# A change to a kernel

A Trainium2 kernel in Tile. Each change is traced through the code before it is run; then its result is given, and at the end why.

## The inputs

From the reference program:

~~~python
D_MODEL = 1024
BATCH = 1
SEQ = 1024
DEPTH = 2
PLE_DIM = 256
D_FF = 4 * D_MODEL
N_EVEN = (DEPTH + 1) // 2
N_ODD = DEPTH // 2
EPS = 1e-6
DIFF_DH = 64
DIFF_HEADS = D_MODEL // 256
DIFF_WIDTH = DIFF_HEADS * 2 * DIFF_DH
SWA_DH = 64
SWA_WIDTH = D_MODEL - DIFF_WIDTH
SWA_HEADS = SWA_WIDTH // SWA_DH
DILATED_CONFIGS = ((128, 1), (512, 4), (2048, 16))
Q_BLOCK = 128
SSM_GROUP_CH = 16
SSM_STATE = 64
SSM_WIDTH = D_MODEL // 2
SSM_GROUPS = SSM_WIDTH // SSM_GROUP_CH
CONV_WIDTH = D_MODEL - SSM_WIDTH
CONV_K = 3
EVEN_IN = 3 * DIFF_WIDTH + 3 * SWA_WIDTH
ODD_IN = SSM_WIDTH + 3 * CONV_WIDTH
kernel_name = 'hybrid_diffattn_dilated_s5_shortconv_trunk'
~~~

The reference program's inputs, by name, type and shape:

~~~text
x: float32 [1, 1024, 1024]
p: float32 [2, 1, 1024, 256]
norm_mix: float32 [2, 1024]
norm_mlp: float32 [2, 1024]
norm_ple: float32 [2, 1024]
w_mlp_in: float32 [2, 1024, 4096]
w_mlp_out: float32 [2, 4096, 1024]
w_ple_proj: float32 [2, 256, 1024]
w_ple_gate: float32 [2, 1024, 1024]
attn_w_in: float32 [1, 1024, 3072]
attn_w_out: float32 [1, 1024, 1024]
diff_lq1: float32 [1, 64]
diff_lk1: float32 [1, 64]
diff_lq2: float32 [1, 64]
diff_lk2: float32 [1, 64]
diff_sub_gain: float32 [1, 128]
rc_w_in: float32 [1, 1024, 2048]
rc_w_out: float32 [1, 1024, 1024]
ssm_lambda_re: float32 [1, 32, 64]
ssm_lambda_im: float32 [1, 32, 64]
ssm_log_dt: float32 [1, 32]
ssm_b_re: float32 [1, 32, 64, 16]
ssm_b_im: float32 [1, 32, 64, 16]
ssm_c_re: float32 [1, 32, 16, 64]
ssm_c_im: float32 [1, 32, 16, 64]
ssm_d: float32 [1, 32, 16]
ssm_w_glu: float32 [1, 512, 512]
conv_w: float32 [1, 3, 512]
norm_final: float32 [1024]
~~~

## The kernel

This version passes the check below. Parts that the changes do not touch are left out, as marked.

~~~python
# ... lines 1 to 3 stand in the diff
from concourse import mybir
from contextlib import ExitStack
F32 = mybir.dt.float32
F32R = mybir.dt.float32r
BF16 = mybir.dt.bfloat16
I32 = mybir.dt.int32
AF = mybir.ActivationFunctionType
ALU = mybir.AluOpType
PSUM = bass.MemoryType.PSUM
DRAM = bass.MemoryType.DRAM
LEFT, RIGHT = "left", "right"
P = 128
T = 1024
H = 512
D = 1024
KB = D // P
FB = 32
EPS = 1e-6
NEG = -1e30
class Weave:
# ... lines 24 to 27 left out
    def add(self, lane, wait, f):
        self.lanes.setdefault(lane, []).append((self.now + wait, f))
    def fill_one(self):
        c = next(self.fill, None)
        if c is None:
# ... lines 33 to 36 left out
    def drain(self, until):
        while not until():
            heads = sorted((l[0][0], n) for n, l in self.lanes.items() if l)
            due = heads and heads[0][0] <= self.now
            if (not due or self.filled < self.main) and self.fill_one():
                continue
            lane = heads[0][1]
            _, f = self.lanes[lane].pop(0)
# ... lines 45 to 51 left out
class Trunk:
    def __init__(self, tc, A):
        self.tc, self.nc, self.A = tc, tc.nc, A
        self.mx = None
        self.n_maps = 6
        self.post = self.chained = lambda *chain: None
        self.new = False
    def hi(self, out, in_, scale=1.0):
        self.nc.scalar.activation(out, in_, AF.Copy, scale=scale)
    def lo(self, out, full, hi):
        self.nc.vector.tensor_tensor(out, full, hi.bitcast(F32), ALU.subtract)
    def wtile(self, src, keep=None):
        raw = self.wp.tile([P, 1024], F32, tag="wr", bufs=2, name="wr")
        self.nc.sync.dma_start(raw, src)
        pool, n = (keep, KB - 3) if keep else (self.wp, 3)
        h = pool.tile([P, 1024], F32R, tag="wh", bufs=n, name="wh")
        l = pool.tile([P, 1024], F32R, tag="wl", bufs=n, name="wl")
        self.hi(h, raw)
# ... lines 70 to 77 stand in the diff
    def bank(self, w=H):
        pool = self.mp
        if self.mx is not None:
            pool = self.mp if self.bn % 8 < 2 else self.mx
            self.bn += 1
        t = pool.tile([P, 512], F32, tag="mm", name="mm")
        return t[:, :w]
    def rstd_split(self, acc, pool, width, tags, tags2=("z", "z", 4), bank=None):
        nc = self.nc
        ah = pool.tile([P, width], F32R, tag=tags[0], bufs=tags[2], name="rs_a")
        al = pool.tile([P, width], F32R, tag=tags[1], bufs=tags[2], name="rs_b")
        self.hi(ah, acc)
        self.lo(al, acc, ah)
        def sums(ps):
            nc.tensor.matmul(ps, self.ones, ah, start=True, stop=False)
            nc.tensor.matmul(ps, self.ones, al, start=False, stop=True)
        return self.rstd_of(sums, pool, width, tags2, bank or self.bank)
    def rstd_sum(self, accs, pool, width, tags, bank=None):
        def sums(ps):
            for a in accs:
                self.nc.tensor.matmul(ps, self.ones.bitcast(F32), a, start=a is accs[0], stop=a is accs[-1])
        return self.rstd_of(sums, pool, width, tags, bank or self.bank)
    def rstd_of(self, sums, pool, width, tags2, bank):
        nc = self.nc
        def fin(out, n_mean, eps, eng=nc.vector):
            ps = bank(width)
# ... lines 104 to 110 left out
            if eng is nc.vector:
# ... lines 112 to 118 left out
    def xsplit(self, h, g, xp):
        a = xp.tile([P, T], F32R, tag="xh", bufs=KB, name="xh")
        b = xp.tile([P, T], F32R, tag="xl", bufs=KB, name="xl")
        self.hi(a, h, scale=g)
        self.nc.vector.scalar_tensor_tensor(b, h, g, a.bitcast(F32), ALU.mult, ALU.subtract)
        return a, b
    def gain(self, i, k):
        return self.gains[:, i * KB + k : i * KB + k + 1]
    def run(self):
        tc, nc, A = self.tc, self.nc, self.A
        pool = tc.tile_pool
        with pool(name="w", bufs=1, side=LEFT) as self.wp, \
             pool(name="c", bufs=1, side=LEFT) as self.cp, \
             pool(name="dr", bufs=1, space=DRAM) as self.dp, \
             pool(name="mm0", bufs=2, space=PSUM) as self.mp, \
             tc.manual_schedule(engines={mybir.EngineType.PE}):
            self.log_exp()
            self.weng = nc.vector
            self.gains = self.cp.tile([P, 7 * KB], F32, name="gains")
            nc.sync.dma_start(self.gains, A["gains"])
            self.dram()
            nxt = ExitStack()
            xp = nxt.enter_context(pool(name="xs0", bufs=1, side=LEFT))
            for l in range(2):
                if l == 0:
                    self.attention(xp)
                with pool(name=f"md{l}", bufs=6, space=PSUM, reuse_waits="tile") as self.mx, ExitStack() as rs:
# ... lines 146 to 161 stand in the diff
                    if l == 0:
                        self.ple(l, xs, st, tp, xp)
                    else:
                        self.ple_last(xs, st, tp, xp)
                    self.mx = None
            nxt.close()
    def log_exp(self):
        self.tc.keep_in_program_order(self.nc.scalar.preload_act_table_set("natural_log_exp_and_others"))
    def consts(self):
        nc, A, cp = self.nc, self.A, self.cp
        self.ident = cp.tile([P, P], F32, name="ident")
        nc.sync.dma_start(self.ident, A["ident"])
        o = cp.tile([P, P], F32, name="o")
        nc.vector.memset(o, 1.0)
        self.ones = cp.tile([P, P], F32R, name="ones")
        self.hi(self.ones, o)
    def dram(self):
        dp = self.dp
        self.y_d = [[dp.tile([P, T], F32, name=f"y{k}{s}") for s in "hl"] for k in range(KB)]
# ... lines 181 to 186 stand in the diff
        ps = [self.bank() for _ in jobs]
        for k in kbs:
            for (w, xs, col, n), b in zip(jobs, ps):
                s = slice(n * H, n * H + H)
                wk = col(k)
                self.mm3(b, (wk[0], wk[1]), (xs[k][0][:, s], xs[k][1][:, s]), k == kbs[0], k == kbs[-1])
        return ps
    @staticmethod
    def cols(w):
        return lambda k: (w[0][:, k * P : k * P + P], w[1][:, k * P : k * P + P])
    def blocks(self, src, xs, count, kbs, out, lead=2, split=None, pre=()):
        m = 0
        while m < count:
            g = lead if m == 0 else 1
            ws = [pre[m + j] if m + j < len(pre) else self.wtile(src[m + j]) for j in range(g)]
            if m == 0 and split:
                jobs = [(w, self.cols(w), n, self.bank()) for w in ws for n in range(2)]
                for part in (kbs[:split], kbs[split:]):
                    for w, col, n, b in jobs:
                        s = slice(n * H, n * H + H)
                        for k in part:
                            self.mm3(b, col(k), (xs[k][0][:, s], xs[k][1][:, s]), k == kbs[0], k == kbs[-1])
                for j, (_, _, n, b) in enumerate(jobs):
                    out(j // 2, n, b)
                m += g
                continue
            jobs = [(w, xs, self.cols(w), n) for w in ws for n in range(2)]
# ... lines 214 to 216 left out
            else:
                for j, b in enumerate(self.chains(jobs, kbs)):
                    out(m + j // 2, j % 2, b)
            m += g
    def stats_new(self, acc, sq):
        return {"acc": None, "at": acc, "sq": sq}
    def stat_block(self, st, h):
        nc = self.nc
        if st["acc"] is None:
            st["acc"] = st["at"][0].tile([P, T], F32, tag=st["at"][1], bufs=st["at"][2], name="acc")
            nc.scalar.activation(st["acc"], h, AF.Square)
        else:
            sq = st["sq"][0].tile([P, T], F32, tag=st["sq"][1], bufs=st["sq"][2], name="sq")
            nc.scalar.activation(sq, h, AF.Square)
            nc.vector.tensor_tensor(st["acc"], st["acc"], sq, ALU.add)
    def rstd_full(self, st, rp, pool, n_z=4):
        r = rp.tile([P, T], F32, tag="rstd", bufs=1, name="rstd")
        hs = [slice(0, H), slice(H, T)]
        fs = [self.rstd_split(st["acc"][:, s], pool, H, ("z", "z", n_z), ("z", "z", n_z)) for s in hs]
        for f, s in zip(fs, hs):
            f(r[:, s], D, EPS)
        return r
    def y_load(self, xp, k):
        t = [xp.tile([P, T], F32R, tag=x, bufs=KB, name=x) for x in ("xh", "xl")]
# ... lines 241 to 243 left out
    def out_proj(self, l, xp, hp, xq, sp):
        nc, A = self.nc, self.A
        ws = []
        if l:
            ws = [self.wtile(A["w_out"][l * KB + j]) for j in range(3)]
            order = [4, 5, 6, 7, 0, 1, 2, 3]
        else:
            order = list(range(KB))
            self.ys = {}
        ys = self.ys
        for k in order:
            if k not in ys:
                self.y_load(xp, k)
        h, xs, st = {}, [], self.stats_new((sp, "acc", 1), (sp, "sq", 1) if l == 0 else (xp, "rstd", 1))
        def out(m, n, ps):
            if m not in h:
                h[m] = hp.tile([P, T], F32, tag="h", bufs=KB, name="h")
                nc.sync.dma_start(h[m], A["xT"][m] if l == 0 else self.h_d[m])
# ... lines 262 to 268 stand in the diff
    def mlp(self, l, h, xs, st, dp, hp, xq):
        nc, A = self.nc, self.A
        w1 = A["w_m1"][l * FB : (l + 1) * FB]
        nb = 5 if l == 0 else 6
        hid, nxs, nst, r = {}, [], self.stats_new((xq, "rstd", 1), (dp, "hl", nb)), []
        def up(fb, n, ps):
            if not r:
                if l:
                    self.log_exp()
                r.append(self.rstd_full(st, xq, dp))
                self.ss.close()
            s = slice(n * H, n * H + H)
            if fb not in hid:
                hid[fb] = [dp.tile([P, T], F32R, tag=x, bufs=nb, name=x) for x in ("hh", "hl")]
            z = dp.tile([P, H], F32, tag="z", bufs=4, name="z")
            nc.vector.tensor_tensor(z, ps, r[0][:, s], ALU.mult)
            nc.vector.scalar_tensor_tensor(z, z, 0.0, z, ALU.max, ALU.mult)
            self.hi(hid[fb][0][:, s], z)
            self.lo(hid[fb][1][:, s], z, hid[fb][0][:, s])
        def up_blocks(f0, f1, lead=1):
            self.blocks([w1[f] for f in range(f0, f1)], xs, f1 - f0, list(range(KB)), lambda m, n, ps: up(f0 + m, n, ps), lead)
        prep = self.s5_prep() if l == 0 else None
        up_blocks(0, 5, 2)
        for c in range(8):
            if prep:
                next(prep)
            for dp2 in range(4):
                w = self.wtile(A["w_m2"][(l * 8 + c) * 4 + dp2])
                for d in range(2):
                    m = 2 * dp2 + d
                    col = lambda k: tuple(w[j][:, (k - 4 * c) * 256 + d * P : (k - 4 * c) * 256 + d * P + P] for j in range(2))
                    for n in range(2):
                        s = slice(n * H, n * H + H)
                        ps = self.chains([(w, hid, col, n)], list(range(4 * c, 4 * c + 4)))[0]
                        nc.vector.tensor_tensor(h[m][:, s], ps, h[m][:, s], ALU.add)
                    if c == 7:
                        nc.sync.dma_start(self.h2_d[m], h[m])
                        nxs.append(self.xsplit(h[m], self.gain(3 * l + 2, m), xq))
                        self.stat_block(nst, h[m])
            for f in range(4 * c, 4 * c + 4):
                del hid[f]
            if c < 7:
                up_blocks(4 * c + 5, min(4 * c + 9, FB))
# ... lines 312 to 317 stand in the diff
        hn, nxs, st, ld, rs = {}, [], self.stats_new((xp, "rstd", 1), (tp, "sq", 1)), {}, []
        def out(m, n, ps):
            s = slice(n * H, n * H + H)
            if not rs:
                rs.append(self.rstd_full(st0, tp, tp))
            r = rs[0]
            if m not in ld:
                ld[m] = [tp.tile([P, T], F32, tag=x, bufs=n, name=x) for x, n in (("ho", 2), ("pp", 1))]
                nc.sync.dma_start(ld[m][0], self.h2_d[m])
                nc.sync.dma_start(ld[m][1], self.pp_d[l][m])
                hn[m] = tp.tile([P, T], F32, tag="hn", bufs=2, name="hn")
            z = tp.tile([P, H], F32, tag="z", bufs=4, name="z")
            nc.vector.tensor_tensor(z, ps, r[:, s], ALU.mult)
            nc.scalar.activation(z, z, AF.Sigmoid)
            nc.vector.tensor_tensor(z, z, ld[m][1][:, s], ALU.mult)
            ov = hn[m].rearrange("p (t c) -> p c t", t=8)[:, n * 64 : n * 64 + 64, :]
            v = lambda a: a.rearrange("p (c t) -> p c t", t=8)
            nc.vector.tensor_tensor(ov, v(z), v(ld[m][0][:, s]), ALU.add)
            if n:
                nc.sync.dma_start(self.h_d[m], hn[m])
                nxs.append(self.xsplit(hn[m], self.gain(3, m), xp))
                self.stat_block(st, hn[m])
        self.blocks(A["w_pg"][l * KB : (l + 1) * KB], xs, KB, list(range(KB)), out)
        self.st1, self.xs = st, nxs
    def ple_last(self, xs, st0, tp, wp):
        nc, A = self.nc, self.A
        ws, r, last, sq = {}, [], [], []
        he = tp.tile([P, KB * 256], F32, name="he", tag="he", bufs=1)
        def final(hn, acc, s, n):
# ... lines 347 to 350 left out
            else:
                self.log_exp()
# ... lines 353 to 360 left out
            for m in range(KB):
                nc.vector.scalar_tensor_tensor(hn[m], hn[m], self.gain(6, m), rf, ALU.mult, ALU.mult)
                nc.sync.dma_start(A["out"][m][:, s], hn[m])
        for t0, n in ((0, 512), (512, 256), (768, 256)):
            s = slice(t0, t0 + n)
            hn, acc = [], tp.tile([P, H], F32, tag="acc", bufs=2, name="acc")[:, :n]
            done, gate = {}, {}
            def products(m):
                if m not in ws:
                    ws[m] = self.wtile(A["w_pg"][KB + m], wp if m > 2 else None)
                done[m] = self.bank(n)
                for k in range(KB):
                    c = slice(k * P, k * P + P)
                    self.mm3(done[m], (ws[m][0][:, c], ws[m][1][:, c]), (xs[k][0][:, s], xs[k][1][:, s]), k == 0, k == KB - 1)
# ... lines 375 to 378 left out
            def add(m):
# ... lines 380 to 382 left out
                if m == 0:
                    nc.scalar.activation(acc, h, AF.Square)
                else:
                    sq.append(tp.tile([P, H], F32, tag="sq", bufs=3, name="sq")[:, :n])
                    nc.scalar.activation(sq[-1], h, AF.Square)
                    if t0 < 768 or m < KB - 3:
                        nc.vector.tensor_tensor(acc, acc, sq[-1], ALU.add)
                if t0 == 768 and m < 6:
                    nc.scalar.activation(h, h, AF.Copy, scale=self.gain(6, m))
                elif t0 == 768:
                    nc.gpsimd.tensor_scalar(h, h, self.gain(6, m), None, ALU.mult)
            pps = []
            for m in range(KB):
                pps.append(tp.tile([P, H], F32, tag="pp", bufs=3, name="pp")[:, :n])
                nc.sync.dma_start(pps[m], self.pp_d[1][m][:, s])
                if t0 < 768:
                    tag, w = ("hb", 256) if t0 else ("hn", H)
                    hn.append(tp.tile([P, w], F32, tag=tag, bufs=KB, name="hn")[:, :n])
                else:
                    hn.append(he[:, m * n : m * n + n])
                nc.sync.dma_start(hn[m], self.h2_d[m][:, s])
# ... lines 404 to 406 left out
                if not r:
                    r.append(self.rstd_full(st0, tp, tp))
                if m == 2 and last:
                    last.pop()()
# ... lines 411 to 414 left out
            last.append(lambda hn=hn, acc=acc, s=s, n=n: final(hn, acc, s, n))
        self.log_exp()
        last.pop()()
    def pexp(self, out, x, tmp):
        v = self.nc.vector
        n, f, p, i = tmp(), tmp(), tmp(), tmp(I32)
# ... lines 421 to 423 left out
        v.tensor_scalar(n, n, magic, None, ALU.subtract)
# ... lines 425 to 435 left out
    def sincos(self, so, co, x, tmp):
        v = self.nc.vector
        k, r, r2, s, c, q, e1, e2, e3 = [tmp() for _ in range(9)]
        magic = 12582912.0
        v.tensor_scalar(k, x, 0.6366197723675814, magic, ALU.mult, ALU.add)
        v.tensor_scalar(k, k, magic, None, ALU.subtract)
# ... lines 442 to 456 left out
        v.tensor_scalar(q, q, magic, None, ALU.subtract)
# ... lines 458 to 475 left out
    def s5_prep(self):
        nc, A, tc = self.nc, self.A, self.tc
        v = nc.vector
        G = 32
        with tc.tile_pool(name="prep", bufs=1, side=LEFT, reuse_waits="tile") as pr:
            cnt = [0]
            def keep(n, shape=(P, G), dt=F32):
                return pr.tile(list(shape), dt, name=n, tag=n, bufs=1)
            def tmp(dt=F32):
                return pr.tile([P, G], dt, name="tiny", tag="tiny", bufs=13)
# ... lines 486 to 493 left out
            self.pexp(dt, ld, tmp)
            x = tmp()
            v.tensor_tensor(x, lr, dt, ALU.mult)
            self.pexp(mag, x, tmp)
            x = tmp()
            v.tensor_tensor(x, li, dt, ALU.mult)
            self.sincos(sn, cs, x, tmp)
# ... lines 501 to 506 left out
            for n in (1, 2, 4):
# ... lines 508 to 514 left out
                v.tensor_tensor(dst[0], dst[0], v3(m), ALU.subtract)
# ... lines 516 to 519 left out
            for t in range(8):
                for j in range(2):
                    nc.scalar.copy(rv[j][:, t * G : (t + 1) * G], w(j, 7 - t))
            den, nr, cr, ci, y = tmp(), tmp(), keep("cr"), keep("ci"), tmp()
# ... lines 524 to 535 left out
            v.tensor_tensor(ci, ci, y, ALU.subtract)
# ... lines 537 to 542 left out
            for j in range(9):
                c2, s2, y = (tmp(), tmp(), tmp()) if j < 2 else (keep(f"rc{j}"), keep(f"rs{j}"), tmp())
# ... lines 545 to 547 left out
                v.tensor_tensor(c2, c2, y, ALU.subtract)
                v.scalar_tensor_tensor(s2, c, 2.0, s, ALU.mult, ALU.mult)
                rot.append((c2, s2))
# ... lines 551 to 568 left out
    def s5_quad(self, q, pr, pw, rv, cr, ci, rot, sgn, nsgn):
        nc, A = self.nc, self.A
# ... lines 571 to 575 left out
        raw = sm("bc")
# ... lines 577 to 590 left out
        def outer(out, tab, nt, X1, X2):
            m = big("om", nt * 64)
            sh = [P, 4, nt, 16]
# ... lines 594 to 606 left out
        ct, st = big("ct"), big("st")
        c3, s3 = [a.rearrange("p (g k) -> p g k", g=4) for a in (ct, st)]
        v.memset(c3[:, :, 0:1], 1.0)
        v.memset(s3[:, :, 0:1], 0.0)
        for j in range(7):
# ... lines 612 to 614 left out
            lo, hi = slice(0, n), slice(n, 2 * n)
# ... lines 616 to 646 left out
    def recurrent(self, xp):
        tc, nc, A = self.tc, self.nc, self.A
        with tc.tile_pool(name="rc", bufs=1, side=RIGHT, reuse_waits="tile") as self.ap:
# ... lines 650 to 668 left out
    def rc_run(self, xp):
        nc, A, ap = self.nc, self.A, self.ap
        v = nc.vector
        zt = lambda n="z": ap.tile([P, H], F32, name=n, tag="z", bufs=10)
# ... lines 673 to 683 left out
        def rt():
# ... lines 685 to 695 left out
        def uproj(sb, outer=False):
# ... lines 697 to 699 left out
            def mm(ps, t, k):
                c = slice((k % 4) * 256, (k % 4) * 256 + 256)
                s = slice(t * P, t * P + P)
                self.mm3(ps, (self.xs[k][0][:, s], self.xs[k][1][:, s]), (w[k // 4][0][:, c], w[k // 4][1][:, c]), k == 0, k == KB - 1)
            def out(ps, t):
                nc.scalar.activation(u4[:, :, t, :], ps.rearrange("p (g c) -> p g c", c=16), AF.Copy, scale=self.rT[:, t : t + 1])
# ... lines 706 to 780 left out
        for _ in uproj(0, True):
# ... lines 782 to 792 left out
        def quad(q):
# ... lines 794 to 808 left out
            def f_s():
# ... lines 810 to 815 left out
                S, t2 = zt("S"), zt("t2")
# ... lines 817 to 821 left out
                X = zt("X")
# ... lines 823 to 838 left out
            def f_y():
# ... lines 840 to 844 left out
                mm = nc.tensor.matmul
# ... lines 846 to 907 left out
        tc, nc, A = self.tc, self.nc, self.A
        with tc.tile_pool(name="at", bufs=1, side=RIGHT) as self.ap, \
# ... lines 910 to 916 left out
    def at_start(self, xp):
        nc, A, ap = self.nc, self.A, self.ap
        v = nc.vector
        w = {}
        self.xs = [[xp.tile([P, T], F32R, tag=t, bufs=KB, name=t) for t in ("xh", "xl")] for k in range(KB)]
        ps = {(x, n): (self.sp.tile([P, 512], F32, name="S", tag="S") if x == "k" else self.tp.tile([P, 512], F32, name="tp", tag="tp", bufs=2))
              for x in "kq" for n in range(2)}
        acc = [ap.tile([P, T], F32, name="acc", tag="p", bufs=self.n_maps) for _ in range(2)]
        both = [slice(0, H), slice(H, T)]
# ... lines 926 to 930 left out
        for k in range(KB):
            x = ap.tile([P, T], F32, name="x", tag=("k0", "k1", "p")[k % 3], bufs=(2, 2, self.n_maps)[k % 3])
            if k == 0:
                raw = self.wp.tile([P, 1024], F32, tag="wr", bufs=2, name="wr")
# ... lines 935 to 957 left out
        self.r0 = ap.tile([P, T], F32, name="rstd", tag="rstd", bufs=1)
# ... lines 959 to 962 left out
        banks = [lambda w: self.o_half(H), lambda w: self.sp.tile([P, 512], F32, name="S", tag="S")]
        rs = [self.rstd_sum([a[:, s] for a in acc], ap, H, ("z", "z", 4), b) for s, b in zip(both, banks)]
        for s, r in zip(both, rs):
            r(self.r0[:, s], D, EPS)
        for _ in range(8):
# ... lines 968 to 978 left out
    def ple_proj(self, l, m0, m1):
        nc, A, ap = self.nc, self.A, self.ap
        ps = []
        ms = range(m0, m1)
        w = {ms[0] // 4: self.wtile(A["w_pp"][2 * l + ms[0] // 4])}
        for k in range(2):
            raw = self.wp.tile([P, T], F32, tag="wr", bufs=2, name="praw")
# ... lines 986 to 1019 left out
        nc, A, cp = self.nc, self.A, self.cp
# ... lines 1021 to 1036 left out
    def qk_out(self, i, which, n, ps):
# ... lines 1038 to 1042 left out
        h = ap.tile([P, H], F32R, name="zh", tag="z", bufs=4)
        self.hi(h, z)
        l = ap.tile([P, H], F32R, name="zl", tag="z", bufs=4)
# ... lines 1046 to 1056 left out
        for j, (dst, a, b) in enumerate(out):
            c = j % 2
            me, ot = slice(64 * c, 64 * c + 64), slice(64 - 64 * c, 128 - 64 * c)
# ... lines 1060 to 1081 left out
        for tb in range(8):
# ... lines 1083 to 1098 left out
    def v_out(self, vc, tb, ps):
# ... lines 1100 to 1104 left out
        rt = self.rT0[:, tb : tb + 1]
# ... lines 1106 to 1109 left out
    def at_run(self, v0):
# ... lines 1111 to 1148 left out
        banks = {"S": [0.0] * 3, "tp": [0.0] * 2, "o": [0.0], "mm": [0.0] * 2}
        live, sdone = {}, {}
        def post(at, *chain):
            for e, n in chain:
                at = max(at + 0.13, free[e]) + (0.1 + n / 1200 if e == "a" else 0.07 + n / 960)
                free[e] = at
            return at
# ... lines 1156 to 1191 left out
            def f():
                cost = self.emit_s(u, live)
                t["maps"] += 1
                at = t["now"]
                for n in range(0, w, 512):
                    k = min(512, w - n)
                    at += 2 * k / 2400
                    e = post(at, ("d", k))
                    take("S", e)
                e = post(e, ("a", w))
                if i < 4 and c:
                    self.combine(u, live)
                    t["maps"] -= 1
                    e = post(e, ("d", 1), ("d", 1), ("d", w))
                if c or i >= 4:
                    sdone[st, c, qb] = e + 0.13
                if qb == 7 and c:
                    state["s"] = i + 1
                return cost
            return when, i, f
        def t_tasks(st, c):
            i, qp = st
            box = {}
            def mk_t(kp):
# ... lines 1216 to 1220 left out
                def f():
                    if kp == 0:
                        box["maps"] = [live.pop((i, c or 0, qb)) for qb in (2 * qp, 2 * qp + 1)]
                    u = self.trans(box["maps"], qp, kp)
                    wd = 384 if kp == qp else 512
                    at = urgent(t["now"] + 0.43, ("a", wd), ("d", wd)) + 0.13
                    take("tp", at)
                    t["th"] += 1
                    lanes["pv"].append(((lambda: max(at, banks["o"][0] if kp == 0 else 0.0)), i, mk_pv(kp, u)))
                    if kp == qp:
                        t["maps"] -= 2
                    return 0.43
                return when, i, f
            def mk_pv(kp, u):
                def f():
                    if kp == 0:
                        box["o"] = self.o_half()
                    self.pvu(i, c or 0, qp, kp, u, box["o"])
                    t["th"] -= 1
                    cost = 0.64 if i < 4 else 0.43
                    if kp == qp:
                        at = t["now"] + cost
                        if i < 4:
                            sq = self.out_a(st, box["o"], live)
                            e = urgent(at, ("a", 256), ("a", 256))
                            take("o", e)
                            add_u(e, i, sq)
                        else:
                            bc = self.out_b(st, c, box["o"], live)
                            e = urgent(at, ("a", 256), ("d", 256))
                            take("o", e)
                            if c:
                                add_u(e, i, bc)
                        if qp == 3 and c != 0:
                            state["pv"] = i
                    return cost
                return f
            return [mk_t(kp) for kp in range(qp + 1)]
        def add_u(e, i, f):
            def u():
                nxt = f()
                at = t["now"] + 0.25
                if nxt:
                    at = urgent(at, *[("d", 2)] * 3, ("a", 2), ("a", 2), *[("d", 2)] * 4)
                    add_u(at, i, nxt)
                else:
                    at = post(at, ("d", 256))
                    post(at, ("a", 256), ("d", 256))
                take("S", at)
                return 0.25
            lanes["u"].append(((lambda: max(e + 0.13, banks["S"][0])), i, u))
        for st in steps:
# ... lines 1273 to 1275 left out
        self.post = lambda *chain: post(t["now"], *chain)
        self.chained = chained
        while any(lanes.values()):
            due = {x: lanes[x][0][0]() if lanes[x] else None for x in lanes}
            lane = next((x for x in ('t', 'pv', 's', 'u') if due[x] is not None and due[x] <= t["now"]), None)
            if (lane is None or t["fill"] < t["main"] - 2.0) and fill_step():
                continue
            if lane is None:
                due = {x: lanes[x][0][0]() if lanes[x] else None for x in lanes}
                lane = min((x for x in lanes if due[x] is not None), key=lambda x: due[x])
                if fill_due() < due[lane] and fill_step(True):
                    continue
            run_one(lane)
        self.post = self.chained = lambda *chain: None
        while step() is not None:
            pass
    def o_half(self, w=256):
        if self.o2 is None:
# ... lines 1294 to 1300 left out
    def emit_s(self, u, live):
        nc, ap = self.nc, self.ap
        i, c, qb, st = u
# ... lines 1304 to 1309 left out
        q = slice(qb % 4 * P, qb % 4 * P + P)
# ... lines 1311 to 1313 left out
        for n in range((w + 511) // 512):
            k = slice(n * 512, min(w, n * 512 + 512))
            S = self.sp.tile([P, 512], F32, name="S", tag="S")[:, : k.stop - k.start]
# ... lines 1317 to 1325 left out
        live[i, c, qb] = pt
# ... lines 1327 to 1329 left out
        i, c, qb, st = u
# ... lines 1331 to 1337 left out
    def trans(self, maps, qp, kp):
# ... lines 1339 to 1341 left out
        for kb in (2 * kp, 2 * kp + 1):
            off = (kb % 2) * 256
            js = (0, 1) if 2 * qp >= kb else (1,)
            for n, j in enumerate(js):
                nc.tensor.transpose(tps[:, off + n * P : off + n * P + P], maps[j][:, kb * P : kb * P + P], self.ident)
            spans.append((kb, off, len(js) * P))
# ... lines 1348 to 1350 left out
        with self.tc.high_priority():
            self.hi(th[:, :wd], tps[:, :wd])
            self.lo(tl[:, :wd], tps[:, :wd], th[:, :wd])
        return th, tl, spans
    def pvu(self, i, c, qp, kp, unit, o):
        nc = self.nc
        th, tl, spans = unit
        for kb, off, n in spans:
            q = slice(off, off + n)
            oq = o[:, 256 - n : 256]
            first, fin = kb == 0, kb == 2 * qp + 1
            v = self.vt[i // 2, kb]
            if i < 4:
                h0 = (i % 2) * 256
                self.mm3(oq, (v[:, h0 : h0 + 128], v[:, h0 + 128 : h0 + 256]), (th[:, q], tl[:, q]), first, fin)
            else:
                h0 = ((i % 2) * 2 + c) * 128
                vv = v[:, h0 : h0 + 128]
                nc.tensor.matmul(oq, vv, th[:, q], start=first, stop=False)
                nc.tensor.matmul(oq, vv, tl[:, q], start=False, stop=fin)
    def out_a(self, st, o, live):
# ... lines 1372 to 1374 left out
        ob = ap.tile([P, 256], F32, name="ob", tag="ob", bufs=2)
        sq = ap.tile([P, 256], F32, name="sq2", tag="z", bufs=4)
        with self.tc.high_priority():
            nc.scalar.copy(ob, o)
            nc.scalar.activation(sq, o, AF.Square)
        tiny = lambda n: ap.tile([P, 2], F32, name=n, tag="tiny", bufs=6)
        def sums():
            ps = self.sp.tile([P, 512], F32, name="S", tag="S")
# ... lines 1383 to 1396 left out
            def scale():
                ps = self.spread([f[:, j : j + 1].to_broadcast([P, P]) for j in range(2)])
                y = ap.tile([P, 256], F32, name="y", tag="y", bufs=1)
                v.scalar_tensor_tensor(y, ob, self.sg, ps, ALU.mult, ALU.mult)
# ... lines 1401 to 1403 left out
    def out_b(self, st, c, o, live):
# ... lines 1405 to 1409 left out
        with self.tc.high_priority():
            t = ap.tile([64, 256], F32, name="of", tag="ob", bufs=2)
            nc.scalar.copy(t, o[64:128])
# ... lines 1413 to 1418 left out
        d = ap.tile([P, 256], F32, name="rden", tag="ob", bufs=2)
        nc.scalar.copy(d.rearrange("p (q d) -> p q d", d=64), den.unsqueeze(2).to_broadcast([P, 4, 64]))
# ... lines 1421 to 1425 left out
    def spread(self, fs):
        ps = self.sp.tile([P, 512], F32, name="S", tag="S")[:, :256]
        for j, f in enumerate(fs):
            self.nc.tensor.matmul(ps[:, j * P : j * P + P], f, self.ident, start=True, stop=True)
        return ps
    def y_out(self, st, y):
# ... lines 1432 to 1435 left out
        self.hi(yh, y)
        self.lo(yl, y, yh)
        s = slice(qp * 256, qp * 256 + 256)
        nc.sync.dma_start(self.y_d[i][0][:, s], yh.bitcast(F32))
        nc.sync.dma_start(self.y_d[i][1][:, s], yl.bitcast(F32))
def mtiles(w):
    k, m = w.shape
    return w.reshape(k // P, P, m // P, P).transpose(2, 1, 0, 3).reshape(m // P, P, k)
def host(I):
    import numpy as np
    f = lambda n: np.asarray(I[n])
    c = np.ascontiguousarray
    A = {}
    A["xT"] = c(f("x")[0].T).reshape(KB, P, T)
    g = [f("norm_mix")[0], f("norm_mlp")[0], f("norm_ple")[0], f("norm_mix")[1], f("norm_mlp")[1], f("norm_ple")[1], f("norm_final")]
    A["gains"] = c(np.stack(g).reshape(7 * KB, P).T)
    A["ident"] = np.eye(P, dtype=np.float32)
# ... lines 1453 to 1455 left out
        q0 = (0 if i < 4 else 1536) + (i % 4) * P
        qk += [w[:, q0 : q0 + P], w[:, q0 + 512 : q0 + 512 + P]]
    A["w_in0"] = c(np.stack([mtiles(b)[0] for b in qk]))
    v = []
    for vc in range(4):
        v0 = (1024 if vc < 2 else 2560) + (vc % 2) * 256
        v.append(w[:, v0 : v0 + 256].reshape(2, 4, P, 256).transpose(0, 2, 1, 3).reshape(2, P, 1024))
    A["w_v0"] = c(np.concatenate(v))
    d = np.arange(P)[:, None] + 896 - np.arange(T)[None, :]
    ta = np.where(d >= 0, 0.0, NEG)
    cnt = (d <= 128).astype(int) + ((d % 4 == 0) & (d <= 512)) + (d % 16 == 0)
    tb = np.where((d >= 0) & (cnt > 0), 8.0 * np.log(np.maximum(cnt, 1)), NEG)
# ... lines 1468 to 1474 stand in the diff
    gb, gc, xt = [mtiles(w[:, 512 + j * 512 : 1024 + j * 512]) for j in range(3)]
    A["w_c"] = c(np.stack([x[j] for j in range(4) for x in (gc, xt, gb)]))
    A["w_glu"] = c(f("ssm_w_glu")[0].reshape(4, P, 2, 256).transpose(2, 1, 0, 3)).reshape(2, P, 1024)
    A["conv_w"] = c(f("conv_w")[0].reshape(3, 4, P).transpose(2, 0, 1)).reshape(P, 12)
    lam = np.stack([f("ssm_lambda_re")[0].T, f("ssm_lambda_im")[0].T, np.broadcast_to(f("ssm_log_dt")[0], (64, 32))], 1)
    A["s5_lam"] = c(np.concatenate([lam, lam])).reshape(P, 96)
    br, bi = [f(n)[0].transpose(1, 0, 2) for n in ("ssm_b_re", "ssm_b_im")]
    cr, ci = [f(n)[0].transpose(2, 0, 1) for n in ("ssm_c_re", "ssm_c_im")]
    bc = np.stack([np.concatenate(x) for x in ((br, bi), (bi, br), (cr, ci), (ci, cr))], 1)
    A["s5_bc"] = c(bc.reshape(P, 4, 8, 64).transpose(2, 0, 1, 3)).reshape(8, P, 256)
    A["s5_d"] = c(f("ssm_d")[0].T)
    A["sgn"] = np.concatenate([-np.ones((64, 1)), np.ones((64, 1))]).astype(np.float32)
    pt = f("p")[:, 0].transpose(0, 2, 1)
    A["pT"] = c(np.stack([pt[0], pt[1].reshape(256, P, 8).transpose(0, 2, 1).reshape(256, T)])).reshape(2, 2, P, T)
    A["w_pp"] = c(f("w_ple_proj").reshape(2, 2, P, 2, 512).transpose(0, 3, 2, 1, 4)).reshape(4, P, 1024)
    l = np.stack([f(n)[0] for n in ("diff_lq1", "diff_lk1", "diff_lq2", "diff_lk2")]).reshape(1, 256)
    A["lqk"] = c(np.broadcast_to(l, (P, 256)))
    A["sub_gain"] = c(f("diff_sub_gain")[0].reshape(P, 1))
    return A
def kernel(**inputs):
    import numpy as np
    import concourse.bacc as bacc
    from concourse.bass_utils import run_bass_kernel_spmd
    arrays = host(inputs)
    nc = bacc.Bacc("TRN2", target_bir_lowering=False, num_devices=1)
    A = {n: nc.dram_tensor(n, a.shape, mybir.dt.from_np(a.dtype), kind="ExternalInput").ap() for n, a in arrays.items()}
# ... lines 1501 to 1504 left out
    y = got.reshape(D, 8, P).transpose(2, 1, 0).reshape(1, T, D)
    return np.ascontiguousarray(y)
~~~

## The check

Each version is built for the chip and then run in the instruction-level simulator with its race detector on. The run must end, and the outputs must be finite and agree with the reference within bounds. A version can fail by a data race, a semaphore race, a deadlock, NaN or inf, wrong values, a read of memory that it has not written, or a refusal by the build. The simulator fills memory that was never written with NaN and refuses most reads of bytes that still belong to an earlier tile. Tile gives a tile its slot at its first write; tiles of one tag take their slots in the order in which the code first writes them, while other ready work may be reordered; a deadlock over slots is found when the kernel is built.

## Change 1, to the kernel above

~~~diff
--- before.py
+++ after.py
@@ -1,3 +1,4 @@
+import functools
 import math
 import concourse.bass as bass
 import concourse.tile as tile
@@ -70,8 +71,8 @@
         self.post(("a", 1024))
         self.weng.tensor_tensor(l, raw, h.bitcast(F32), ALU.subtract)
         return h, l
-    def mm3(self, ps, L, R, first, last):
-        mm = self.nc.tensor.matmul
+    def mm3(self, ps, L, R, first, last, more=False):
+        mm = functools.partial(self.nc.tensor.matmul, skip_group_check=more)
         mm(ps, L[0], R[0], start=first, stop=False)
         mm(ps, L[0], R[1], start=False, stop=False)
         mm(ps, L[1], R[0], start=False, stop=last)
@@ -146,16 +147,30 @@
                     self.bn = 0
                     if l == 1:
                         self.recurrent(xp)
-                    xq = rs.enter_context(pool(name=f"xq{l}", bufs=1, side=RIGHT, reuse_waits="tile"))
-                    hs = ExitStack()
-                    hp = hs.enter_context(pool(name=f"h{l}", bufs=1, side=RIGHT, reuse_waits="tile"))
-                    self.ss = ExitStack()
-                    sp = self.ss.enter_context(pool(name=f"st{l}", bufs=1, side=RIGHT, reuse_waits="tile"))
-                    h, xs, st = self.out_proj(l, xp, hp, xq, sp)
-                    nxt.close()
-                    with pool(name=f"hid{l}", bufs=1, side=LEFT, reuse_waits="tile") as dp:
-                        xs, st = self.mlp(l, h, xs, st, dp, hp, xq)
-                    hs.close()
+                    hs, self.ss = ExitStack(), ExitStack()
+                    if l == 0:
+                        xq = rs.enter_context(pool(name=f"xq{l}", bufs=1, side=RIGHT, reuse_waits="tile"))
+                        hp = hs.enter_context(pool(name=f"h{l}", bufs=1, side=RIGHT, reuse_waits="tile"))
+                        sp = self.ss.enter_context(pool(name=f"st{l}", bufs=1, side=RIGHT, reuse_waits="tile"))
+                        h, xs, st = self.out_proj(l, xp, hp, xq, sp)
+                        nxt.close()
+                        with pool(name=f"hid{l}", bufs=1, side=LEFT, reuse_waits="tile") as dp:
+                            xs, st = self.mlp(l, h, xs, st, dp, hp, xq)
+                        hs.close()
+                    else:
+                        hp = hs.enter_context(pool(name=f"h{l}", bufs=1, side=RIGHT, reuse_waits="tile"))
+                        sp = self.ss.enter_context(pool(name=f"st{l}", bufs=1, side=RIGHT, reuse_waits="tile"))
+                        h, xs, st = self.out_proj(l, xp, hp, None, sp)
+                        nxt.close()
+                        with pool(name=f"xo{l}", bufs=1, side=LEFT, reuse_waits="tile") as xo:
+                            X = self.up_operands(l, h, st, sp, xo)
+                            self.ss.close()
+                            hs.close()
+                            with pool(name=f"up{l}", bufs=1, side=RIGHT, reuse_waits="tile") as up:
+                                self.mlp_up(l, X, up)
+                        xq = rs.enter_context(pool(name=f"xq{l}", bufs=1, side=RIGHT, reuse_waits="tile"))
+                        with pool(name=f"dn{l}", bufs=1, side=LEFT, reuse_waits="tile") as dn:
+                            xs, st = self.mlp_down(l, dn, xq)
                     nxt = ExitStack()
                     xp = nxt.enter_context(pool(name=f"xs{l + 1}", bufs=1, side=LEFT, reuse_waits="tile"))
                     tp = rs.enter_context(pool(name=f"pl{l}", bufs=1, side=RIGHT, reuse_waits="tile"))
@@ -181,6 +196,10 @@
         self.pp_d = [[dp.tile([P, T], F32, name=f"pp{l}{m}") for m in range(KB)] for l in range(2)]
         self.s5_d = [[dp.tile([P, 512], F32, name=f"s5_{q}_{j}") for j in range(8)] for q in range(8)]
         self.g_d = [[dp.tile([P, T], F32, name=f"g{k}{s}") for s in "hl"] for k in range(4)]
+        self.h1_d = [dp.tile([P, T], F32, name=f"ha{k}") for k in range(KB)]
+        self.o1_d = [dp.tile([P, 1024], F32, name=f"oa{g}") for g in range(8)]
+        self.o2_d = [dp.tile([P, 2048], F32, name=f"ob{g}") for g in range(8)]
+        self.o4_d = [dp.tile([P, 4096], F32, name=f"ot{g}") for g in range(8)]
         self.h2_d = [dp.tile([P, T], F32, name=f"hm{k}") for k in range(KB)]
         self.h_d = [dp.tile([P, T], F32, name=f"h{k}") for k in range(KB)]
     def chains(self, jobs, kbs):
@@ -262,7 +281,10 @@
             s = slice(n * H, n * H + H)
             nc.vector.tensor_tensor(h[m][:, s], ps, h[m][:, s], ALU.add)
             if n:
-                xs.append(self.xsplit(h[m], self.gain(3 * l + 1, m), xq))
+                if xq is None:
+                    nc.sync.dma_start(self.h1_d[m], h[m])
+                else:
+                    xs.append(self.xsplit(h[m], self.gain(3 * l + 1, m), xq))
                 self.stat_block(st, h[m])
         self.blocks(A["w_out"][l * KB : (l + 1) * KB], ys, KB, order, out, 2 if l == 0 else 3, None if l == 0 else 4, ws)
         return h, xs, st
@@ -312,6 +334,219 @@
         if prep:
             for _ in prep:
                 pass
+        return nxs, nst
+    def split(self, full, pool, tags, bufs):
+        w = full.shape[-1]
+        h, l = [pool.tile([P, w], F32R, tag=t, bufs=bufs, name=t) for t in tags]
+        self.hi(h, full)
+        self.lo(l, full, h)
+        return h, l
+    def up_operands(self, l, h, st, sp, xo):
+        nc = self.nc
+        v = nc.vector
+        lt, rt = slice(0, H), slice(H, T)
+        if l:
+            self.log_exp()
+        r = self.rstd_full(st, sp, sp)
+        X = {}
+        def norm(k, s):
+            v.scalar_tensor_tensor(h[k][:, s], h[k][:, s], self.gain(3 * l + 1, k), r[:, s], ALU.mult, ALU.mult)
+        def put(p, k, full):
+            X[p, k] = self.split(full, xo, (f"x{p}{k}h", f"x{p}{k}l"), 1)
+        for k in range(4):
+            norm(k, lt)
+            put(1, k, h[k][:, lt])
+        for k in range(4):
+            norm(k + 4, lt)
+            put(2, k, h[k + 4][:, lt])
+        for k in range(4):
+            a, b = h[k], h[k + 4]
+            norm(k, rt)
+            norm(k + 4, rt)
+            t1, t2 = [sp.tile([P, H], F32, tag="t", bufs=4, name=f"t{j}") for j in range(2)]
+            v.tensor_tensor(t1, a[:, rt], a[:, lt], ALU.subtract)
+            v.tensor_tensor(t2, b[:, rt], t1, ALU.subtract)
+            put(6, k, t2)
+            put(5, k, t1)
+            v.tensor_tensor(b[:, lt], b[:, lt], t2, ALU.subtract)
+        for k in range(4):
+            a, b = h[k], h[k + 4]
+            v.tensor_tensor(a[:, rt], b[:, rt], a[:, rt], ALU.subtract)
+            put(7, k, a[:, rt])
+            put(3, k, b[:, rt])
+        for k in range(4):
+            put(4, k, h[k + 4][:, lt])
+        return X
+    def mlp_up(self, l, X, up):
+        nc, A = self.nc, self.A
+        v = nc.vector
+        lt, rt = slice(0, H), slice(H, T)
+        tt = v.tensor_tensor
+        tmp = lambda n: up.tile([P, H], F32, tag="u", bufs=4, name=n)
+        def pair(mp):
+            raw = []
+            for j in range(2):
+                raw.append(self.wp.tile([P, 1024], F32, tag="wr", bufs=2, name="wr"))
+                nc.sync.dma_start(raw[j], A["w_m1"][l * FB + 2 * mp + j])
+            a11, a12, a21, a22 = [raw[j // 2][:, (j % 2) * H : (j % 2) * H + H] for j in range(4)]
+            w = {}
+            def put(ps, ops):
+                for j, p in enumerate(ps):
+                    w[p] = [o[:, j * H : j * H + H] for o in ops]
+            put((1, 2), self.split(raw[0], self.wp, ("wh", "wl"), 3))
+            s12, s34 = [up.tile([P, 1024], F32, tag="sf", bufs=2, name=f"sf{j}") for j in range(2)]
+            tt(s12[:, lt], a21, a22, ALU.add)
+            tt(s12[:, rt], s12[:, lt], a11, ALU.subtract)
+            put((5, 6), self.split(s12, up, ("sh", "sl"), 2))
+            tt(s34[:, lt], a11, a21, ALU.subtract)
+            tt(s34[:, rt], a12, s12[:, rt], ALU.subtract)
+            put((7, 3), self.split(s34, up, ("sh", "sl"), 2))
+            put((4,), self.split(a22, up, ("ah", "al"), 2))
+            bank, c = {}, {}
+            z = {}
+            def zt(j):
+                if j not in z:
+                    z[j] = up.tile([P, 1024], F32, tag="zp", bufs=3, name=f"z{j}")
+                return z[j]
+            g, e = mp // 2, mp % 2
+            def mm(p, k):
+                b = {1: 1, 2: 1, 6: 6, 5: 5, 3: 5, 7: 7, 4: 7}[p]
+                if b not in bank:
+                    bank[b] = self.bank()
+                ks = slice(k * P, k * P + P)
+                self.mm3(bank[b], [o[:, ks] for o in w[p]], X[p, k], k == 0 and p == b, k == 3, p != b)
+            def out(p):
+                if p == 1:
+                    c["u1"] = tmp("u1")
+                    nc.scalar.copy(c["u1"], bank[1])
+                elif p == 6:
+                    c["u2"] = tmp("u2")
+                    tt(c["u2"], bank[6], c["u1"], ALU.add)
+                elif p == 2:
+                    nc.scalar.activation(zt(1)[:, lt], bank[1], AF.Relu)
+                elif p == 5:
+                    c["u5"] = tmp("u5")
+                    tt(c["u5"], bank[5], c["u2"], ALU.add)
+                elif p == 7:
+                    tt(zt(2)[:, rt], bank[7], c["u5"], ALU.add)
+                elif p == 3:
+                    z1 = zt(1)
+                    tt(z1[:, rt], bank[5], c["u2"], ALU.add)
+                    nc.scalar.activation(z1[:, rt], z1[:, rt], AF.Relu)
+                    nc.scalar.activation(z1, z1, AF.Square)
+                    nc.sync.dma_start(self.o1_d[g][:, e * H : e * H + H], z1[:, lt])
+                else:
+                    z1, z2 = zt(1), zt(2)
+                    tt(z2[:, lt], bank[7], c["u2"], ALU.add)
+                    nc.scalar.activation(z2, z2, AF.Relu)
+                    nc.scalar.activation(z2, z2, AF.Square)
+                    two = lambda d: d.rearrange("p (b e t) -> p b e t", e=2, t=H)[:, :, e, :]
+                    both = lambda t: t.rearrange("p (b t) -> p b t", t=H)
+                    nc.sync.dma_start(two(self.o2_d[g]), both(z2))
+                    ta, tb = [up.tile([P, 1024], F32, tag="tt", bufs=2, name=f"tt{j}") for j in range(2)]
+                    tt(ta[:, lt], z1[:, rt], z1[:, lt], ALU.subtract)
+                    tt(ta[:, rt], z2[:, rt], ta[:, lt], ALU.subtract)
+                    tt(tb[:, lt], z2[:, rt], z1[:, rt], ALU.subtract)
+                    tt(tb[:, rt], z2[:, lt], ta[:, rt], ALU.subtract)
+                    for j, t in enumerate((ta, tb)):
+                        nc.sync.dma_start(two(self.o4_d[g])[:, 2 * j : 2 * j + 2], both(t))
+            return mm, out
+        first = [pair(0), pair(1)]
+        for k in range(4):
+            for mm, _ in first:
+                mm(1, k)
+        for _, out in first:
+            out(1)
+        for j, p in [(0, 2), (1, 2)] + [(j, p) for j in range(2) for p in (6, 5, 7, 3, 4)]:
+            mm, out = first[j]
+            for k in range(4):
+                mm(p, k)
+            out(p)
+        for mp in range(2, FB // 2):
+            mm, out = pair(mp)
+            for p in (1, 6, 2, 5, 7, 3, 4):
+                for k in range(4):
+                    mm(p, k)
+                out(p)
+    def mlp_down(self, l, dn, xq):
+        nc, A = self.nc, self.A
+        tt = nc.vector.tensor_tensor
+        lt, rt = slice(0, H), slice(H, T)
+        z_d = {1: (self.o1_d, 0), 2: (self.o2_d, 0), 3: (self.o2_d, 1), 5: (self.o4_d, 0), 6: (self.o4_d, 1), 7: (self.o4_d, 2), 4: (self.o4_d, 3)}
+        def a(x, y, g):
+            t = dn.tile([P, 1024], F32, tag="raw", bufs=5, name="raw")
+            nc.sync.dma_start(t, A["w_m2"][((l * 8 + g) * 2 + x - 1) * 2 + y - 1])
+            return t
+        def zop(p, g):
+            t = dn.tile([P, 1024], F32, tag="zr", bufs=3, name="zr")
+            d, j = z_d[p]
+            nc.sync.dma_start(t, d[g][:, j * 1024 : j * 1024 + 1024])
+            return self.split(t, dn, ("zh", "zl"), 3)
+        def wop(full):
+            return self.split(full, self.wp, ("wh", "wl"), 3)
+        def prod(banks, w, z, first, last, more=False):
+            for j in range(4):
+                for e in range(2):
+                    c = slice(e * H + j * P, e * H + j * P + P)
+                    s = slice(e * H, e * H + H)
+                    self.mm3(banks[j], [o[:, c] for o in w], [o[:, s] for o in z], first and e == 0, last and e == 1, more)
+        four = lambda: [self.bank() for _ in range(4)]
+        sf = lambda n: dn.tile([P, 1024], F32, tag="sf", bufs=2, name=n)
+        u = [dn.tile([P, H], F32, tag=f"u{j}", bufs=1, name="u") for j in range(4)]
+        h, nxs, nst = [], [], self.stats_new((xq, "rstd", 1), (dn, "zr", 3))
+        def post(m):
+            nc.sync.dma_start(self.h2_d[m], h[m])
+            nxs.append(self.xsplit(h[m], self.gain(3 * l + 2, m), xq))
+            self.stat_block(nst, h[m])
+        b1 = four()
+        for p in (1, 2):
+            for g in range(8):
+                w = wop(a(1, p, g))
+                prod(b1, w, zop(p, g), p == 1 and g == 0, g == 7, p == 2)
+                if p == 1 and g in (3, 4):
+                    for m in range(g * 4 - 12, g * 4 - 8):
+                        h.append(dn.tile([P, T], F32, tag=f"h{m}", bufs=1, name="h"))
+                        nc.sync.dma_start(h[m], self.h1_d[m])
+            for j in range(4):
+                if p == 1:
+                    nc.scalar.copy(u[j], b1[j])
+                else:
+                    tt(h[j][:, lt], b1[j], h[j][:, lt], ALU.add)
+        b6, b5 = four(), four()
+        for g in range(8):
+            a21, a22, a11 = a(2, 1, g), a(2, 2, g), a(1, 1, g)
+            s1 = sf("s1")
+            tt(s1, a21, a22, ALU.add)
+            tt(a11, s1, a11, ALU.subtract)
+            prod(b6, wop(a11), zop(6, g), g == 0, g == 7)
+            prod(b5, wop(s1), zop(5, g), g == 0, g == 7)
+        for j in range(4):
+            tt(u[j], b6[j], u[j], ALU.add)
+        for j in range(4):
+            tt(h[4 + j][:, rt], b5[j], h[4 + j][:, rt], ALU.add)
+        b7 = four()
+        for g in range(8):
+            a11, a21, a12, a22 = a(1, 1, g), a(2, 1, g), a(1, 2, g), a(2, 2, g)
+            s3 = sf("s3")
+            tt(s3, a11, a21, ALU.subtract)
+            prod(b7, wop(s3), zop(7, g), g == 0, g == 7)
+            tt(a12, s3, a12, ALU.add)
+            tt(a12, a12, a22, ALU.subtract)
+            prod(b5, wop(a12), zop(3, g), False, g == 7, True)
+        for j in range(4):
+            tt(h[j][:, rt], u[j], h[j][:, rt], ALU.add)
+            tt(u[j], b7[j], u[j], ALU.add)
+            for s in (lt, rt):
+                tt(h[4 + j][:, s], u[j], h[4 + j][:, s], ALU.add)
+        for j in range(4):
+            tt(h[j][:, rt], b5[j], h[j][:, rt], ALU.add)
+            post(j)
+        b4 = four()
+        for g in range(8):
+            prod(b4, wop(a(2, 2, g)), zop(4, g), g == 0, g == 7)
+        for j in range(4):
+            tt(h[4 + j][:, lt], b4[j], h[4 + j][:, lt], ALU.add)
+            post(4 + j)
         return nxs, nst
     def ple(self, l, xs, st0, tp, xp):
         nc, A = self.nc, self.A
@@ -1468,7 +1703,9 @@
     A["tab"] = np.stack([ta, tb]).astype(np.float32)
     A["w_out"] = c(np.concatenate([mtiles(f("attn_w_out")[0]), mtiles(f("rc_w_out")[0])]))
     A["w_m1"] = c(np.concatenate([mtiles(x) for x in f("w_mlp_in")]))
-    A["w_m2"] = c(f("w_mlp_out").reshape(2, 8, 4, P, 4, 256).transpose(0, 1, 4, 3, 2, 5)).reshape(64, P, 1024)
+    w2 = f("w_mlp_out")
+    w2 = [c(w2[0].reshape(8, 4, P, 4, 256).transpose(0, 3, 2, 1, 4)), c(w2[1].reshape(8, 2, 2, P, 2, 4, P).transpose(0, 4, 2, 3, 1, 5, 6))]
+    A["w_m2"] = c(np.concatenate([x.reshape(32, P, 1024) for x in w2]))
     A["w_pg"] = c(np.concatenate([mtiles(x) for x in f("w_ple_gate")]))
     w = f("rc_w_in")[0]
     A["w_u"] = c(np.concatenate([w[:, j * 256 : j * 256 + 256].reshape(2, 4, P, 256).transpose(0, 2, 1, 3).reshape(2, P, 1024) for j in range(2)]))
~~~

### Trace

1. Hunks in order.
 - Import of functools. `mm3` gains `more`, passed as `skip_group_check`.
 - `run`: layer 0 keeps its pools. Layer 1 opens h1, st1, xo1 (left), up1 (right), then xq1 (right) and dn1 (left).
 - `dram`: new DRAM tiles `h1_d`, `o1_d`, `o2_d`, `o4_d`.
 - `out_proj`: with `xq is None`, h is stored to `h1_d` and no split is made.
 - New `split`, `up_operands`, `mlp_up`, `mlp_down`: tags x{p}{k}h/l, t, u, sf, sh/sl, ah/al, zp, tt, raw, zr, zh/zl, u0..3, h0..7, wr, wh/wl; banks through `self.bank`.
 - `host`: `w_m2` is built per layer.

2. `mm3`. Does the default path change? With `more=False` the start and stop flags are as before. With `more=True` a group that had stopped is resumed with start False. The Trainium skill's PSUM page says that such a matmul adds where the bit is set, and that a `first_mm` on that bank and quadrant clears bits. Whether another start can hit the resumed bank is taken up in steps 6 and 9.

3. `out_proj` at l=1. `nc.sync.dma_start(self.h1_d[m], h[m])` runs at n=1, after both halves of h[m] are added. The later in-place `norm` writes h[m], a write after a read that Tile orders. `sq` comes from (xp, "rstd"), used before `nxt.close()`. The returned empty `xs` is not read in the layer-1 branch.

4. `up_operands` algebra. Blocks: B11 = h[k] left, B12 = h[k] right, B21 and B22 the same of h[k+4]. X1 = B11, X2 = B21; t1 = B12−B11 (X5); t2 = B22−t1 (X6); h[k+4] left becomes B21−t2 (X4, sign flipped); h[k] right becomes B22−B12 (X7); X3 = B22. Does an overwrite precede a use? `put(2, k, ...)` runs before `tt(b[:, lt], b[:, lt], t2)`, and t1 is taken before `a[:, rt]` is replaced. The gain index is 3·1+1 = 4, norm_mlp of layer 1, and r now multiplies before the product instead of after. Nothing is lost.

5. `mlp_up` weights. raw[0] is output tile 2mp, raw[1] is 2mp+1; left columns are k 0..3, right columns k 4..7. s12 = (a21+a22, that minus a11) for 5, 6; s34 = (a11−a21, a12−S2) for 7, 3; a22 for 4. Products: bank 1 ends as P1+P2 = C11. u2 = P1+P6. u5 = P5+u2. `zt(2)[:, rt]` = P7+u5 = C22. Bank 5 ends as P5+P3, plus u2 = C12. Bank 7 ends as P7+P4, plus u2 = C21, the flipped sign matching X4. These are Winograd's seven products.

6. Banks in `mlp_up`. Each pair takes four banks, b = 1, 6, 5, 7, and the first two pairs take eight in the order 1(0), 1(1), 6, 5, 7 of pair 0, then of pair 1. `self.bn % 8 < 2` gives any eight consecutive calls two mp and six md tiles, exactly 2+6 slots. Pair 2's first bank is the ninth call and falls in the pool of 1(0), which is released after `out(2)` of pair 0. `k == 0 and p == b` starts only P1, P6, P5, P7, each on its own bank, so no start clears a bank that is later resumed. `out(1)` reads bank 1 before P2 writes it, and Tile serializes the pair.

7. Can the slots of `first = [pair(0), pair(1)]` deadlock? sh/sl have 2 bufs; pair 0 fills both, so pair 1's (5,6) split waits for pair 0's P6 and P5. PE order is P1(0), P1(1), P2(0), P2(1), then pair 0's 6, 5, 7, 3, 4. P1(1) and P2(1) need only wh/wl, tag bufs 3, second slot. `out(1)` and `out(2)` on ScalarE are traced after the waiting split, but only PE is in manual order and other ready work may be reordered, so they are not stuck behind it. wr: pair 1's raws wait for pair 0's splits of raw and a22 and for the `tt` calls that make s12 and s34 from them, none of which needs PE. sf: s12(1) needs the split of s12(0) and `tt(s34[:, rt], a12, s12[:, rt])`, both already free to run. No cycle closes.

8. u, 4 bufs: u1(0), u1(1), u2(0), u5(0); u2(1) takes u1(0)'s slot, read last by u2(0); u5(1) can take u5(0)'s, read last in pair 0's `out(7)`. zp, 3 bufs: z1(0), z1(1), z2(0); z2(1) needs z1(0), last read in pair 0's `out(4)`, which precedes it. Middle pair 8: 3 u and 2 zp tiles, fitting. Last pair mp=15: g=7, e=1, within 8 tiles. Both halves of z1 and z2 are written before `nc.scalar.activation(z1, z1, AF.Square)` and its z2 twin.

9. DRAM layout. `two(self.o2_d[g])` places C21 at b=0, C22 at b=1; o4 holds T1, T2, T3, T4 at b=0..3. `z_d` gives 2→(o2,0), 3→(o2,1), 5→0, 6→1, 7→2, 4→3: all agree. A 1024-wide read at j·1024 contains e=0 and e=1, both written by mp = 2g, 2g+1. Host: rows split (g, e, y, P), columns (x, j, P); the transpose yields [(g,x,y), P, e, j, P], read as ((8+g)·2+x−1)·2+y−1 and column e·512+j·128. Feature tile 4g+2e+y−1 equals 2mp+(y−1). For layer 0, transpose (0,3,2,1,4) reproduces the old c, dp2, P, k, 256 order.

10. `mlp_down`. b1 holds P1, copied to u, then P2 is added with start False; h[j] left gets C11. h loads at p=1, g=3 (m 0..3) and g=4 (m 4..7), ahead of use. u = P1+P6. h[4+j] right gets P5; b5 then takes P3. S4 = S3 + a12 − a22 equals A12−S2. h[j] right gets u+P5+P3. u+P7 goes to both halves of h[4+j]; P4 to its left. Each `post` follows the last add. Banks: b6+b5 are eight consecutive calls; b7 falls on b6's pools, b4 on b5's, each read out earlier in the code. No start touches b5 between P5 and P3, since b7 uses other tiles.

11. Space is close, so it is summed in KiB per partition, wp 32 and c unchanged. The former layer-1 sum at `out_proj` was wp 32 + xs1 68 + xq1 68 + h1 32 + st1 4 = 204 + c. New: xo 112 + h 32 + st 24 + 32 = 200 + c. Up phase: 112 + (8+8+16+8+12+8 = 60) + 32 = 204 + c, or 208,896 bytes + c, as before. Down phase: dn 20+12+24+8+8+32 = 104, xq 68, wp 32: 204 + c. The peak is not raised. Pools close last-in first-out on each side (`self.ss` before `hs`).

12. Legality. Each VectorE `tt` has at most one PSUM input (bank with u or h). Narrow PSUM writes do not occur. Relu and Square sit in every table set, per the Trainium skill's ScalarE page. In `mlp_down`, sq shares tag zr with three slots and equal shape; sq tiles are freed by the add, with no wait on later loads.

13. Weighing: no fault was found. The riskiest access is the resumed accumulation on banks 1, 5, 7 and on b1 and b5 after a readout; it is closed by `k == 0 and p == b` in `mlp_up` and by the `first` argument of `prod` in `mlp_down`, together with the separate bank tiles and `more` set for the resumed products. Second is the space, no higher than the former peak. The residual risk is an unseen rule of the builder or the accuracy bound under Winograd sums. The forecast is a pass.

Verdict before the run: it passes the check (chance of passing: 82 in 100).

### Result

The version passed the check. It also gave the right result on a Trainium2 chip.

## Why change 1 passed

A near version deadlocked:

~~~text
DeadlockException: Deadlock detected!
Tile sh_16684 (needed by I-16686, InstActivation from kernel.py::60) is waiting for a slot of tag 'sh' (without tag= or offset=, a tile's tag is its name) of pool 'up1' (bufs=2); all of that tag's slots are held by sh_16656, sh_16662.
Tile wr_17064 (needed by I-17065, InstDMACopy from kernel.py::389) is waiting for a slot of tag 'wr' (without tag= or offset=, a tile's tag is its name) of pool 'w' (bufs=2); all of that tag's slots are held by wr_16924, wr_16926.
[cut]
~~~

From that version to this one (the hunks that bear on the fault; 9 others are left out):

~~~diff
--- before.py
+++ after.py
@@ -446,16 +453,14 @@
             return mm, out
         first = [pair(0), pair(1)]
-        for p in (1, 2, 6, 5, 7, 3, 4):
-            if p == 1:
-                for k in range(4):
-                    for mm, _ in first:
-                        mm(p, k)
-                for _, out in first:
-                    out(p)
-                continue
-            for mm, out in first:
-                for k in range(4):
-                    mm(p, k)
-                out(p)
+        for k in range(4):
+            for mm, _ in first:
+                mm(1, k)
+        for _, out in first:
+            out(1)
+        for j, p in [(0, 2), (1, 2)] + [(j, p) for j in range(2) for p in (6, 5, 7, 3, 4)]:
+            mm, out = first[j]
+            for k in range(4):
+                mm(p, k)
+            out(p)
         for mp in range(2, FB // 2):
             mm, out = pair(mp)
~~~

The easiest place to break is the first two pairs in `mlp_up`, because `put((5, 6), self.split(s12, up, ("sh", "sl"), 2))` and the `put((7, 3), ...)` after it fill both sh slots with pair 0's operands. Pair 1's (5, 6) split needs the first of those slots, and that slot is free only after pair 0's products 6 and 5.

The near version ran `for p in (1, 2, 6, 5, 7, 3, 4)` with the pairs inside. PE, which `tc.manual_schedule` keeps in code order, met 6 of pair 0, then 6 of pair 1, then 5 of pair 0. Product 6 of pair 1 needs the missing split, and product 5 of pair 0 stands behind it, so the ring closes.

The message fits: sh_16684 waits, with sh_16656 and sh_16662 holding both slots. They are likely pair 1's first split and pair 0's two. The wr_17064 wait is likely a consequence in later pairs.

This version has `for j in range(2) for p in (6, 5, 7, 3, 4)`: PE runs pair 0's 6 and 5, which frees the slot, before it reaches pair 1's 6. The message gives the waiting tile and the tiles that hold the tag's slots; that a slot is released only after all accesses to its tile is Tile's rule, and the order is the code's. The build stopped the near version, so nothing of it reached a chip.

The trace in hindsight. The forecast was right. Step 7 decided it: it put pair 1's split behind pair 0's P6 and P5, took the PE order as "then pair 0's 6, 5, 7, 3, 4", and found no cycle. The near version's order, with the two pairs interleaved, is what that step excludes.

Step 12 is false in "Relu and Square sit in every table set, per the Trainium skill's ScalarE page": that page names relu, copy, identity and abs as the functions in every set, and does not list Square among them. Step 2 is wrong in pointing to step 9 for the resumed bank: step 9 is the DRAM layout, and steps 6 and 10 take the bank up.

Recounted and right: the eight banks of step 6, the u and zp counts of step 8, and 204 KiB plus c in step 11. Step 13 ranked the resumed accumulation as riskiest; the shown failure concerns slots. The result settles its doubts about the builder and the accuracy bound.

To carry over. When products of two interleaved groups share operand slots and one engine runs in code order, list that order and check that, where all of a tag's slots are held, every reader of the slot to be freed comes before the first instruction needing the next tile of that tag.
